# A change to a kernel

A Trainium2 kernel in raw Bass. Each change is traced through the code before it is run; then its result is given, and at the end why.

## The inputs

From the reference program:

~~~python
D_MODEL = 1024
BATCH = 1
SEQ = 512
DEPTH = 2
EPS = 1e-6
ROPE_THETA = 500000.0
Q_BLOCK = 128
D_FF = 2816
NEG_BIG = -1e30
FORCE_SCORE = 1e9
A_HEADS = 6
A_Q_RANK = 192
A_KV_RANK = 128
A_NOPE = 64
A_ROPE = 32
A_V = 64
B_HEADS = 6
B_KV_GROUPS = 2
B_HPG = B_HEADS // B_KV_GROUPS
B_DH = 64
B_ROT = B_DH // 4
CMP_LEN = 32
CMP_STRIDE = 16
SLC_LEN = 64
SLC_TOPN = 16
WINDOW = 512
C_HEADS = 4
C_DH = 32
C_ROT = C_DH // 4
MIX_WIDTH = A_HEADS * A_V + B_HEADS * B_DH + C_HEADS * 2 * C_DH
A_COLS = A_Q_RANK + A_KV_RANK + A_ROPE
B_COLS = B_HEADS * B_DH + 6 * B_KV_GROUPS * B_DH + 3 * B_HEADS
C_COLS = 3 * C_HEADS * 2 * C_DH
IN_COLS = A_COLS + B_COLS + C_COLS
DEPTH_2 = 1
D_MIX = D_MODEL
ATTN_HEAD_DIM = 64
ATTN_HEADS = (D_MIX // 2) // ATTN_HEAD_DIM
ATTN_WIDTH = ATTN_HEADS * ATTN_HEAD_DIM
DILATED_PATTERNS = ((128, 1), (512, 4), (2048, 16))
ALIBI_MAX_BIAS = 8.0
HGRN_KEY_DIM = 128
HGRN_VAL_DIM = 128
HGRN_HEADS = (D_MIX - ATTN_WIDTH) // HGRN_VAL_DIM
def setup_inputs(seed=0):
    out = dict(first_inputs(seed))
    for name, value in second_inputs(seed + 1).items():
        if name != "x":
            out[name + "_2"] = value
    return out
def setup_inputs(seed=0):
    import zlib
    import numpy as np
    out = dict(_drawn_inputs(seed))
    spreads = {}
    factors = {'ffn1_norm': 3.199,
     'mla_q_norm': 8.0,
     'mla_kv_norm': 5.676,
     'nsa_pe_k': 7.491,
     'diff_lk2': 2.71,
     'diff_sub_norm': 3.958,
     'ffn2_norm': 3.801,
     'norm1_w_2': 3.356,
     'attn_q_norm_w_2': 7.552,
     'attn_k_norm_w_2': 8.0,
     'hgrn_lb_fwd_2': 7.317,
     'hgrn_lb_bwd_2': 8.0,
     'hgrn_out_norm_w_2': 5.171,
     'norm2_w_2': 4.223}
    for name, (base, spread) in spreads.items():
        noise = np.random.default_rng([zlib.crc32(name.encode()), seed]).standard_normal(out[name].shape)
        drawn = base * np.exp(spread * noise) if base else spread * noise
        out[name] = jnp.asarray(drawn.astype(out[name].dtype))
    for name, factor in factors.items():
        out[name] = (out[name] * factor).astype(out[name].dtype)
    return out
~~~

## The kernel

This version passes the check below. Parts that the changes do not touch are left out, as marked.

~~~python
import math
import numpy as np
import concourse.bass as bass
from concourse import mybir
F32 = mybir.dt.float32
F32R = mybir.dt.float32r
BF16 = mybir.dt.bfloat16
I32 = mybir.dt.int32
ALU = mybir.AluOpType
ACT = mybir.ActivationFunctionType
AX = mybir.AxisListType
P = 128
D = 1024
T = 512
LAYERS = 2
KC = D // P
NT = T // P
D_FF = 2816
FFN_ITEMS = D_FF // P
EPS = 1e-6
THETA = 500000.0
NEG = -1e30
A_HEADS, A_QR, A_NOPE, A_ROPE = 6, 192, 64, 32
# ... lines 24 to 27 left out
CMP_LEN, CMP_STRIDE = 32, 16
N_CMP = (T - CMP_LEN) // CMP_STRIDE + 1
# ... lines 30 to 46 left out
MIX_ITEMS = 13
# ... lines 48 to 57 left out
COL_SUB = 96
# ... lines 59 to 63 left out
N_ROWS = ROW_OUT + H_DK + 32
C_ID, C_BLK, C_TRI = 0, 128, 256
# ... lines 66 to 81 left out
    for at, period, first, half in ((C_RA, P, 64, 16), (C_RB, 64, 0, 8), (C_RC, 32, 0, 4)):
# ... lines 83 to 87 left out
        last = np.arange(N_CMP) * CMP_STRIDE + CMP_LEN - 1
        c[:, C_CMP + i * N_CMP:C_CMP + (i + 1) * N_CMP] = np.where(last[None] <= (i * P + p)[:, None], 0, NEG)
    c[:, C_ROWM] = p >= CMP_LEN - 1
    for n, (period, first, rot) in enumerate(((P, 64, A_ROPE), (64, 0, B_ROT), (32, 0, C_ROT))):
# ... lines 92 to 97 left out
    mult = np.zeros(dist.shape)
# ... lines 99 to 109 left out
class Count:
    def __init__(self):
        self.at, self.own, self.reg, self.rate, self.mark = {}, {}, None, {}, {}
# ... lines 113 to 117 left out
    def next(self, sem, n=1, lag=0):
        self.at[sem.name] = self.at.get(sem.name, 0) + n
        return self.value(sem, self.at[sem.name] - lag)
    def skip(self, sem, n=1):
        self.at[sem.name] = self.at.get(sem.name, 0) + n
    def one(self, sem, n=1):
        self.own[sem.name] = self.own.get(sem.name, 0) + n
        return n
    def made(self, sem, lag=0):
        return self.value(sem, self.own.get(sem.name, 0) - lag)
# ... lines 128 to 137 left out
def program(nc, ffn_w, mix_w, second_w, moe_w, x_in, pos_in, cols_in, rows_in, const_in, const2_in, out):
# ... lines 139 to 154 left out
    rows = sb("rows", N_ROWS)
# ... lines 156 to 159 left out
    rms = sb("rms", T)
# ... lines 161 to 167 left out
    bank = [banks[:, b] for b in range(8)]
    def new(*names):
        made = [nc.alloc_semaphore(n) for n in names]
        return made if len(names) > 1 else made[0]
# ... lines 172 to 181 left out
    hid_ready, turned, gu_high = new("hid_ready", "turned", "gu_high")
    down_high_ready, x_high, x_split, cleared, rest_split, y_high, aff_copied = new("down_high_ready", "x_high", "x_split", "cleared", "rest_split", "y_high", "aff_copied")
    piece_high, piece_split = new("piece_high", "piece_split")
    prod_ready, taken_act, taken_dve = new("prod_ready", "taken_act", "taken_dve")
    rot_ready, cos_done, rope_done = new("rot_ready", "cos_done", "rope_done")
    fold_ready, fold_copied, fold_split = new("fold_ready", "fold_copied", "fold_split")
# ... lines 188 to 194 stand in the diff
    keys_ready, diag_mm, diag_put, head_mm, head_out = new("keys_ready", "diag_mm", "diag_put", "head_mm", "head_out")
    logit_ready, logit_max, logit_exp, aff_ready = new("logit_ready", "logit_max", "logit_exp", "aff_ready")
    affT_ready, slotT_ready, slot_ready = new("affT_ready", "slotT_ready", "slot_ready")
# ... lines 198 to 202 left out
    cst = lambda at, n=1, r=slice(0, P): const[r, at:at + n]
    ident = cst(C_ID, P)
    ident16, tri16 = mask16[:, 0:P], mask16[:, P:2 * P]
    cmp16 = lambda i: mask16[:, 2 * P + i * N_CMP:2 * P + (i + 1) * N_CMP]
    col = lambda at, r=slice(0, P): cols[r, at:at + 1]
# ... lines 208 to 210 left out
    QB, KB = chunks(9728, 3), chunks(11264, 4)
    VB = view(13312, NT * 256, a=NT)
    GATE = view(14336, NT * 18, a=NT)
    KCMP, VCMP, HID = view(14408, N_CMP), view(14440, 2 * 64, a=2), view(14568, 2 * N_CMP, a=2)
    QC, KCc = chunks(14640, 2), chunks(15664, 2)
    VC = view(16688, NT * 256, a=NT)
    assert 16688 + 1024 <= 18432
    LAM, CB = small[:, 0:4], small[:, 4:8]
# ... lines 219 to 222 left out
    MIXED_HI, MIXED_LO = h_lo, h_hi
# ... lines 224 to 232 left out
    TURN, VALUES = 3, 4
# ... lines 234 to 287 left out
        return dict(terms=terms, p0=p0, rows=rows_, n=n, dst=dst, scale=scale, need=need, free=free, add=add, piece=piece)
    FRESH_HI = rounded("fresh_hi", "mix", 14336, 4096).rearrange("p (b n) -> p b n", b=2)
    def piece(item, at, width, c0, n, jobs, fresh=2, turns=2):
        cut = lambda a: a[:, item % SLOTS, 0:KC * width].rearrange("p (k n) -> p k n", k=KC)[:, :, c0:c0 + n]
# ... lines 292 to 299 left out
    def feats(outs, v_hi=h_hi, v_lo=h_lo, add=False):
        return lambda hi, lo: [job([t for k in range(KC) for t in in_parts(hi[:, k, c:c + p0 + m], lo[:, k, c:c + p0 + m], v_hi[:, k, :], v_lo[:, k, :])],
                                   p0, m, T, dst, scale, add=add) for c, m, dst, p0, scale in outs]
# ... lines 303 to 311 left out
    def pieces(plan, width, item, at, fresh=2, turns=2):
# ... lines 313 to 333 left out
        r, at = [], 0
# ... lines 335 to 351 left out
    def project_out(b, hi=MIXED_HI, lo=MIXED_LO):
        r, at = [], 0
        for n, width in enumerate((384, 384, 256)):
            plan = [(c, min(256, width - c), feats([(P * j, P, x[:, 3 * n + c // P + j], 0, None) for j in range(min(2, (width - c) // P))],
                                                   hi, lo, add=True)) for c in range(0, width, 256)]
# ... lines 357 to 359 left out
    def project_second(b):
# ... lines 361 to 363 left out
        r, at = [], 0
        for n in range(11):
            if n < 6:
                plan = [(0, 256, toks(256, [tok[n][:, i] for i in range(NT)])), (256, 128, take(1))]
            else:
                plan = [(0, 256, take(2))] + ([(256, 128, take(1))] if n < 10 else [])
            r += pieces(plan, 384 if n < 10 else 256, b + n, at, turns=3)
# ... lines 371 to 407 stand in the diff
            for m in (2 * n, 2 * n + 1):
                s = slice(64 * (m % 2), 64 * (m % 2) + 64)
# ... lines 410 to 424 stand in the diff
        return [dict(src=[x[:, k] for k in range(KC)], dst=[h[:, k] for k in range(KC)], gain=[col(at + k) for k in range(KC)],
                     rows=[P] * KC, ones=ones, width=D)]
    def norm_final():
        return [dict(norm_x(COL_FINAL)[0], dst=[x[:, k] for k in range(KC)])]
    def norm_mla(l):
        a = COL_MLAQ + 2 * l
        return [dict(src=[CQ[:, 0], CQ[0:64, 1]], dst=[CQ[:, 0], CQ[0:64, 1]], gain=[col(a), col(a + 1, slice(0, 64))],
                     rows=[P, 64], ones=ones, width=A_QR),
# ... lines 433 to 462 left out
    per_layer = 2 * FFN_ITEMS + MIX_ITEMS
# ... lines 464 to 469 left out
    def release(sem_, n):
        counts[sem_.name] = counts.get(sem_.name, 0) + n
# ... lines 472 to 488 left out
    def _(sp):
# ... lines 490 to 497 left out
        def load_loop(n, src, trips):
            with sp.Fori(1, 1 + trips) as i:
                for r in range(SLOTS):
                    done, v = released[n + r]
                    each = released[n + r + 1][1] - v
                    sp.wait_ge(done, (i - 1) * (SLOTS * each) + v)
# ... lines 504 to 517 left out
        for r in range(SECOND_ITEMS):
            if r == 12:
                sp.wait_ge(attended, LAYERS + 1)
# ... lines 521 to 534 left out
        sp.wait_ge(down_used, LAYERS * 2 * FFN_ITEMS * KC + (N_EXPERTS // 2) * KC)
# ... lines 536 to 538 left out
    def _(pool):
# ... lines 540 to 549 left out
        def low_parts():
            for k in range(KC):
                pool.wait_ge(high_ready, c.next(high_ready))
                pool.tensor_tensor(h_lo[:, k], prob[:, k % 2], h_hi[:, k].bitcast(F32), ALU.subtract).then_inc(low_ready, 1)
        def gemm(jobs, parts):
            for n, q in enumerate([j["piece"] for j in jobs if j["piece"]]):
                if n == 1:
                    parts()
                pool.wait_ge(piece_high, c.next(piece_high))
                pool.tensor_tensor(q["lo"], q["raw"], q["hi"].bitcast(F32), ALU.subtract).then_inc(piece_split, 1)
        def transposed(raw, hi, lo):
# ... lines 561 to 569 stand in the diff
                    by = 2 * (a % 4) + e
                    pool.tensor_scalar(v, v, RDEN[:, by:by + 1], u["gate"][e][i] if u["gate"][e] else 1.0, ALU.mult, ALU.mult).then_inc(scaled_ready, 1)
        def mixed_parts():
            transposed(lambda q: h[:, q] if q < 4 else OT[:, q], lambda q: OT_HI[:, q], lambda q: OT_LO[:, q])
        def ffn(base, norm_stage=False):
            def up_low(n):
                w, s = ring[:, (base + n) % SLOTS, 0:2048], W_UP[:, n % 2]
                pool.wait_ge(w_high, c.next(w_high))
                pool.tensor_tensor(s[:, 1], w, s[:, 0].bitcast(F32), ALU.subtract).then_inc(up_split, 1)
            def down_low(n):
                w, s = ring[:, (base + n) % SLOTS, 2048:3072], W_DOWN[:, n % 2]
                pool.wait_ge(w_high, c.next(w_high))
                pool.tensor_tensor(s[:, 1], w, s[:, 0].bitcast(F32), ALU.subtract).then_inc(down_split, 1)
# ... lines 583 to 601 left out
        for l in range(LAYERS):
# ... lines 603 to 605 left out
            gemm(project_one(b + FFN_ITEMS), low_parts)
# ... lines 607 to 609 left out
            for m in range(A_HEADS):
                pool.tensor_copy(KA[64:96, m], KPE[64:96, 0])
# ... lines 612 to 618 stand in the diff
            ffn(b + FFN_ITEMS + MIX_ITEMS)
        pool.dma_start(table[:, 0:N_CONST2], const2_in).then_inc(second_in, 16)
        pool.wait_ge(second_in, 16)
# ... lines 622 to 628 stand in the diff
            for d in range(2):
                pool.wait_ge(scan_ready, c.next(scan_ready))
                pool.wait_ge(decay_ready, c.next(decay_ready, 0))
                pool.tensor_tensor(pair(DD[d][:, 0], NT), BC[d][:, :, P:P + 1].to_broadcast([P, NT, P]),
                                   cum(d), ALU.subtract).then_inc(diff_ready, 1)
        total_less_cum()
        for m in range(H_HEADS):
            pool.wait_ge(head_mm, c.next(head_mm, 1, lag=1))
            pool.memset(AT, 0.0).then_inc(keys_ready, 1)
            pool.tensor_tensor(KSUM, pair(K2[0][:, m], NT), pair(K2[1][:, m], NT), ALU.add).then_inc(keys_ready, 1)
            for n, w in enumerate(LEVELS):
                for d in range(2):
                    if n == 0:
                        pool.wait_ge(fac_ready, c.next(fac_ready))
                    pool.wait_ge(decay_ready, c.next(decay_ready, 1, lag=4))
                    v = cum(d).rearrange("p i (j w) -> p i j w", w=2 * w)
                    r = w if d else w - 1
                    pool.tensor_tensor(DD[d][:, n % 2].rearrange("p (i j w) -> p i j w", i=NT, w=2 * w), v,
                                       v[:, :, :, r:r + 1].to_broadcast([P, NT, 64 // w, 2 * w]), ALU.subtract).then_inc(diff_ready, 1)
# ... lines 648 to 661 left out
        def moe_step(n, last=False):
            if not last or n + 4 < 16:
# ... lines 664 to 667 left out
                pool.tensor_tensor(lo[:, 1024:POOL_COLS], w[:, 1024:POOL_COLS], hi[:, 1024:POOL_COLS], ALU.subtract).then_inc(up_split, 1)
# ... lines 669 to 679 left out
    def _(act):
# ... lines 681 to 684 left out
        def up_high(base, n):
            arrived(base + n)
            act.activation(W_UP[:, n % 2, 0], ring[:, (base + n) % SLOTS, 0:2048], ACT.Copy).then_inc(w_high, 1)
        def down_high(base, n):
            act.wait_ge(down_ready, c.next(down_ready, KC, lag=2 * KC))
            act.activation(W_DOWN[:, n % 2, 0], ring[:, (base + n) % SLOTS, 2048:3072], ACT.Copy).then_inc(w_high, 1)
        def norm(groups, split=False, after=None, splits=()):
            for g in groups:
# ... lines 693 to 701 left out
                act.activation(rms, rms, ACT.Sqrt).then_inc(rms_ready, 1)
            for k in range(KC if split else 0):
                act.wait_ge(normed, c.next(normed))
                act.activation(h_hi[:, k], prob[:, k % 2], ACT.Copy).then_inc(high_ready, 1)
# ... lines 706 to 709 left out
        def highs(jobs):
            todo = [j["piece"] for j in jobs if j["piece"]]
            def high():
                if todo:
# ... lines 714 to 717 left out
                    act.activation(q["hi"], q["raw"], ACT.Copy).then_inc(piece_high, 1)
# ... lines 719 to 733 left out
        def transposed(dst, high=None):
            for q in range(len(dst)):
# ... lines 736 to 739 left out
                act.activation(dst[q], src, ACT.Copy).then_inc(fold_copied, 1)
        def project_mixed(jobs):
            high = highs(jobs)
            high()
            for q in range(4):
                act.activation(OT_HI[:, q], h[:, q], ACT.Copy).then_inc(fold_copied, 1)
# ... lines 746 to 748 left out
        def ffn(base):
            def silu(n):
                act.wait_ge(gu_ready, c.next(gu_ready, lag=2))
# ... lines 752 to 764 left out
            for n in range(SLOTS * (FFN_TRIPS + 1), FFN_ITEMS):
                silu(n)
                if n + 2 < FFN_ITEMS:
# ... lines 768 to 779 stand in the diff
                        n, by = u["tiles"][e][i]["n"], 2 * (a % 4) + e
                        src = PROBS[:, a % 4, e, 0:n] if u["bias"] is not None else SCORES[a % 2][:, e, 0:n]
# ... lines 782 to 811 stand in the diff
        for n in range(3):
            for q in range(2):
# ... lines 814 to 816 left out
        for l in range(LAYERS):
# ... lines 818 to 832 left out
            act.activation(LAM[:, 0:2], LAM[:, 0:2], ACT.Exp).then_inc(for_dve, 1)
# ... lines 834 to 837 left out
            for part in range(2):
                for g in range(B_GROUPS):
                    s = slice(64 * g, 64 * g + 64)
                    act.wait_ge(cmp_bias, c.next(cmp_bias))
# ... lines 842 to 848 stand in the diff
            high()
            high()
# ... lines 851 to 853 left out
            c.skip(down_used, (FFN_ITEMS - 1) * KC)
        norm(norm_final(), after=down_used)
        jobs = project_second(base_second)
        high = highs(jobs)
        norm(norm_x(COL_N1), split=True, after=normed, splits=(high, high))
        gemm(jobs, high, ahead=True)
# ... lines 860 to 866 stand in the diff
        for d in range(2):
            act.activation(K2[d], Z[d], ACT.Sigmoid, scale=-1.0).then_inc(step_act, c.one(step_act))
# ... lines 869 to 886 left out
        for m in range(H_HEADS):
            for n, w in enumerate(LEVELS):
                for d in range(2):
# ... lines 890 to 892 left out
                    act.wait_ge(lvl_ready, c.next(lvl_ready, 1, lag=4))
# ... lines 894 to 896 left out
                if n == 0:
                    for d in range(2):
                        act.wait_ge(off_ready, c.next(off_ready))
                        act.activation(AO[d][:, 0:3].rearrange("p i n -> p (i n)"), bank[4 * d][:, 0:384], ACT.Copy)
                        act.activation(AO[d][:, 3:6].rearrange("p i n -> p (i n)"), bank[4 * d + 1][:, 0:384],
                                       ACT.Copy).then_inc(off_copied, 1)
# ... lines 903 to 905 left out
            act.activation(OH[:, :, P * m:P * m + P], bank[7].rearrange("p (i n) -> p i n", i=NT),
                           ACT.Copy).then_inc(head_out, 1)
# ... lines 908 to 911 left out
        norm(norm_x(COL_N2), after=taken_dve)
# ... lines 913 to 923 left out
        def tokens_high(e, slot):
            act.activation(XP[e][:, 0], XIN[:, :, slot], ACT.Copy).then_inc(x_high, 1)
        def moe_gate_high(n):
            act.wait_ge(moe_in[n % MOE_SLOTS], c.next(moe_in[n % MOE_SLOTS], 16))
            act.activation(MOE_UP_HI[:, n % 2, 0:1024], MOE_SLOT[n % MOE_SLOTS][:, 0:1024], ACT.Copy).then_inc(w_high, 1)
        def moe_up_high(n):
            act.activation(MOE_UP_HI[:, n % 2, 1024:2048], MOE_SLOT[n % MOE_SLOTS][:, 1024:2048], ACT.Copy).then_inc(w_high, 1)
# ... lines 931 to 935 left out
        def moe_step(n, i, first=False, last=False):
# ... lines 937 to 974 left out
    def _(pe):
        c = Count()
        mm = nc.tensor.matmul
# ... lines 978 to 991 left out
        def gemm(jobs, split=True, parts=None):
            for n, j in enumerate(jobs):
# ... lines 994 to 999 left out
                if split:
                    taken = (taken_act, taken_dve)[n % 2]
                    pe.wait_ge(taken, c.next(taken, 1, lag=2))
                else:
                    pe.wait_ge(taken_dve, c.next(taken_dve, 1, lag=4))
# ... lines 1005 to 1010 left out
        def transposed(src, of=range(KC)):
            c.skip(fold_copied, KC - len(of))
            for q in of:
                pe.wait_ge(fold_copied, c.next(fold_copied, 1, lag=2))
# ... lines 1015 to 1017 left out
        def ropes(list_):
            for n, (X, R, cos, sin) in enumerate(list_):
                pe.wait_ge(rope_done, c.next(rope_done, 1, lag=4))
                p0, r = X.start_partition(), X.shape[0]
                mm(bank[n % 4][p0:p0 + r, :], R, X, start=True, stop=True).then_inc(rot_ready, 1)
        def ffn(base):
# ... lines 1024 to 1036 left out
            def down(n):
# ... lines 1038 to 1040 left out
                for q in range(KC):
                    pe.wait_ge(down_used, c.next(down_used, 1, lag=4))
                    mm(bank[4 + q % 4], w[:, 0, P * q:P * q + P], g[:, 1], start=True, stop=False)
                    mm(bank[4 + q % 4], w[:, 0, P * q:P * q + P], g[:, 0], start=False, stop=False)
                    mm(bank[4 + q % 4], w[:, 1, P * q:P * q + P], g[:, 0], start=False, stop=True).then_inc(down_ready, 1)
# ... lines 1046 to 1053 left out
                    down(r)
                c.looped(FFN_TRIPS)
            for n in range(SLOTS * (FFN_TRIPS + 1), FFN_ITEMS):
# ... lines 1057 to 1068 stand in the diff
                    pe.wait_ge(probs_ready, max(exps + 2 * (a - 1), 0))
                sides = [t[i] for t in u["tiles"]]
                n, o = sides[0]["n"], SCORES[a % 2]
                wide = 256 if sides[0]["q"].shape[0] <= 64 else T
                for c0 in range(0, n, wide):
                    for e, t in enumerate(sides):
                        c1 = min(c0 + wide, n)
                        last = mm(o[:, e, c0:c1], t["q"], t["k"][:, c0:c1], start=c0 == 0, stop=True, skip_group_check=True)
                for e, t in enumerate(sides):
                    if t["mask"] is not None:
                        m, at = t["mask"]
                        last = mm(o[:, e, at:at + m.shape[1]], ident16, m, start=False, stop=True, skip_group_check=True)
# ... lines 1081 to 1087 stand in the diff
                        last = nc.tensor.transpose(bank[2 + e][0:t["rows"], P * j:P * j + P],
# ... lines 1089 to 1119 stand in the diff
            ffn(b)
            b += FFN_ITEMS
            norm(norm_x(COL_MIX + 8 * l), into=bank[0])
# ... lines 1123 to 1145 left out
            for g in range(B_GROUPS):
                s = slice(64 * g, 64 * g + 64)
                mm(bank[4][s, 64:64 + N_CMP], w[0][s, 2048:2112], HID[s, 0], start=True, stop=True)
# ... lines 1149 to 1155 stand in the diff
            norm(norm_x(COL_FFN2 + 8 * l))
            ffn(b + MIX_ITEMS)
        norm(norm_final(), into=bank[0])
        norm(norm_x(COL_N1))
        gemm(project_second(base_second), parts=low_ready)
        meet(pe, c, "pe")
# ... lines 1162 to 1168 stand in the diff
        for m in range(H_HEADS):
            for d in range(2):
                pe.wait_ge(qk_ready, c.next(qk_ready))
                pe.wait_ge(off_copied, c.next(off_copied, 0))
                pe.wait_ge(lvl_put, c.next(lvl_put, 0))
                for n, (I, J) in enumerate(PAIRS[d]):
# ... lines 1175 to 1177 left out
            for n, w in enumerate(LEVELS):
                for d in range(2):
# ... lines 1180 to 1182 left out
                    pe.wait_ge(lvl_put, c.next(lvl_put, 1, lag=4))
# ... lines 1184 to 1193 left out
            pe.wait_ge(head_out, c.next(head_out, 1, lag=1))
# ... lines 1195 to 1240 left out
        def moe_step(n, i, first=False, last=False):
            j = n + 2
            if not last or j < 16:
# ... lines 1244 to 1251 left out
                for k in range(KC):
                    mm(o, xs[:, 1, k], hi[:, k], start=k == 0, stop=False)
                    mm(o, xs[:, 0, k], hi[:, k], start=False, stop=False)
                    done = mm(o, xs[:, 0, k], lo[:, k], start=False, stop=k == KC - 1)
# ... lines 1256 to 1263 left out
            if n >= 0:
# ... lines 1265 to 1268 left out
                for s in range(2):
# ... lines 1270 to 1272 left out
                    done = mm(bank[3 + s], g[:, 0], lo[:, w], start=False, stop=n == 15)
# ... lines 1274 to 1286 left out
    def _(dve):
        c = Count()
        V = nc.vector
# ... lines 1290 to 1312 left out
        def norm(groups, split=False, sums=bank[7]):
            for g in groups:
                dve.wait_ge(sq_used, c.next(sq_used, len(g["src"])))
                dve.wait_ge(normed, c.made(normed))
                V.tensor_scalar(rms, sums, 1.0 / g["width"], EPS, ALU.mult, ALU.add).then_inc(ms_ready, 1)
                dve.wait_ge(rms_ready, c.next(rms_ready))
                step(V.reciprocal(rms, rms))
                for k, (s, o, gain, r) in enumerate(zip(g["src"], g["dst"], g["gain"], g["rows"])):
                    if split:
                        o = prob[:, k % 2]
                        dve.wait_ge(low_ready, c.next(low_ready, lag=2))
                    V.scalar_tensor_tensor(o, s, gain, rms[0:r, :], ALU.mult, ALU.mult).then_inc(normed, c.one(normed))
# ... lines 1325 to 1338 left out
        def ropes(list_):
            for n, (X, R, cos, sin) in enumerate(list_):
# ... lines 1341 to 1345 left out
                V.tensor_tensor(X, X, t, ALU.add).then_inc(rope_done, c.one(rope_done))
        def hidden_parts(n):
# ... lines 1348 to 1351 left out
            V.tensor_tensor(g[:, 1], GU[:, n % 2], g[:, 0].bitcast(F32), ALU.subtract).then_inc(gu_ready, c.one(gu_ready))
        def add_down(scale):
            for q in range(KC):
                dve.wait_ge(down_ready, c.next(down_ready))
                dve.wait_ge(down_used, c.made(down_used, lag=KC - 1))
                V.scalar_tensor_tensor(x[:, q], bank[4 + q % 4], scale, x[:, q], ALU.mult, ALU.add).then_inc(down_used, c.one(down_used))
        def ffn():
# ... lines 1359 to 1366 left out
                for r in range(SLOTS):
                    both(r)
                c.looped(FFN_TRIPS)
# ... lines 1370 to 1380 stand in the diff
                    if i == 0:
                        for e in range(2):
                            step(V.scalar_tensor_tensor(HB[:, e], table[:, C2_DIST:C2_DIST + 896], -(2.0 ** -(u["bias"] + e + 1)),
                                                        table[:, C2_MULT:C2_MULT + 896], ALU.mult, ALU.add))
                    at = 384 - P * i
                    dve.wait_ge(pT_ready, max(turns + 2 * (a - 3), 0))
# ... lines 1387 to 1389 left out
                    step(V.scalar_tensor_tensor(src[:, 1], SCORES[a % 2][:, 1], E_DH ** -0.5, HB[:, 1, at:at + T], ALU.mult, ALU.add))
                else:
                    dve.wait_ge(scores_ready, c.next(scores_ready))
                V.tensor_reduce(NM[:, 2 * (a % 2):2 * (a % 2) + 2], src, AX.X, ALU.max, negate=True).then_inc(max_ready, 1)
            def reciprocal(a):
                dve.wait_ge(probs_ready, c.next(probs_ready, 2))
# ... lines 1396 to 1444 stand in the diff
            step(V.tensor_tensor(sqv.rearrange("p (i m n) -> p i m n", i=NT, m=heads), v, v, ALU.mult))
            step(V.tensor_reduce(MS16, sqv.rearrange("p (a n) -> p a n", n=n), AX.X, ALU.add))
            V.tensor_scalar(MS16, MS16, 1.0 / n, EPS, ALU.mult, ALU.add).then_inc(for_act, 1)
# ... lines 1448 to 1457 left out
        for l in range(LAYERS):
            lam_init = 0.8 - 0.6 * math.exp(-0.3 * l)
# ... lines 1460 to 1468 left out
            V.tensor_reduce(LAM[:, 0:2], lp.rearrange("p (a n) -> p a n", a=2), AX.X, ALU.add).then_inc(for_act, 1)
# ... lines 1470 to 1484 left out
                    V.tensor_copy(CB[s, part:part + 1], bank[4 + 2 * part + g][s, 32:33]).then_inc(cmp_bias, 1)
            dve.wait_ge(cmp_ready, c.next(cmp_ready))
            V.tensor_copy(KCMP, bank[4][:, 64:64 + N_CMP])
# ... lines 1488 to 1494 stand in the diff
            ffn()
        norm(norm_final(), sums=bank[0])
        norm(norm_x(COL_N1), split=True)
        gemm(project_second(0))
# ... lines 1499 to 1505 stand in the diff
        step(V.tensor_scalar(LBT, LBT, 1.0, None, ALU.add))
        step(V.reciprocal(LB, LBT))
        step(V.tensor_scalar(OMLB, LB, -1.0, 1.0, ALU.mult, ALU.add))
# ... lines 1509 to 1524 left out
        for m in range(H_HEADS):
# ... lines 1526 to 1538 left out
            def product(n, d):
# ... lines 1540 to 1542 left out
                left, right = (q, k[d]) if d else (k[d], q)
                V.tensor_tensor(o[0], halves(left, w)[0], e[0], ALU.mult)
                V.tensor_tensor(o[1], halves(right, w)[1], e[1], ALU.mult).then_inc(lvl_ready, 1)
            def put(n, d):
# ... lines 1547 to 1549 left out
                mask = table[:, at:at + 64].bitcast(I32).rearrange("p (j w) -> p j w", w=w)
# ... lines 1551 to 1629 left out
        def moe_step(n, i, first=False, last=False):
# ... lines 1631 to 1670 left out
def kernel(**inputs):
# ... lines 1672 to 1709 left out
        mixes.append(items([tiled(v) for v in parts] + [mla] + phi + by_columns(wo)))
# ... lines 1711 to 1726 left out
    for l in range(LAYERS):
        cols[:, COL_SUB + l] = np.tile(a["diff_sub_norm"][l], 2)
# ... lines 1729 to 1751 left out
~~~

## The check

Each version is built for the chip and then run in the instruction-level simulator with its race detector on. The run must end, and the outputs must be finite and agree with the reference within bounds. A version can fail by a data race, a semaphore race, a deadlock, NaN or inf, wrong values, a read of memory that it has not written, or a refusal by the build. The simulator fills memory that was never written with NaN and refuses most reads of bytes that still belong to an earlier tile.

## Change 1, to the kernel above

~~~diff
--- before.py
+++ after.py
@@ -188,7 +188,8 @@
     cmp_ready, cmp_bias, cmp_hid = new("cmp_ready", "cmp_bias", "cmp_hid")
     scores_ready, max_ready, probs_ready = new("scores_ready", "max_ready", "probs_ready")
     den_ready, scaled_ready, pT_ready, pT_copied = new("den_ready", "scaled_ready", "pT_ready", "pT_copied")
-    pv_ready, o_high, o_done, attended = new("pv_ready", "o_high", "o_done", "attended")
+    pv_ready, o_high, attended = new("pv_ready", "o_high", "attended")
+    o_done = new("o_done0", "o_done1")
     o_raw, o_squared, o_sums, o_mean, o_root, o_normed = new("o_raw", "o_squared", "o_sums", "o_mean", "o_root", "o_normed")
     scan_ready, fac_ready, qk_ready, off_ready, off_copied = new("scan_ready", "fac_ready", "qk_ready", "off_ready", "off_copied")
     diff_ready, decay_ready, lvl_ready, lvl_mm, lvl_put = new("diff_ready", "decay_ready", "lvl_ready", "lvl_mm", "lvl_put")
@@ -371,37 +372,49 @@
             at += len(plan)
         return r
     def two(sides, to, first=True, last=True, gate=(None, None), bias=None):
-        return dict(tiles=[t for t, _ in sides], vs=[v for _, v in sides], to=to, first=first, last=last, gate=gate, bias=bias, at=0)
-    def in_order(pairs):
+        return dict(tiles=[t for t, _ in sides], vs=[v for _, v in sides], to=to, first=first, last=last, gate=gate, bias=bias)
+    def one_by_one(pairs):
         at = -1
         for u in pairs:
             at += u["first"]
-            u["at"] = at
-        return pairs
+            u["bank"], u["turn"] = at % 2, at // 2
+        return [(u, i) for u in pairs for i in range(NT)]
+    def side_by_side(left, right):
+        for n, stream in enumerate((left, right)):
+            turn = -1
+            for u in stream:
+                turn += u["first"]
+                u["bank"], u["turn"] = n, turn
+        steps = [[(u, i) for u in stream for i in range(NT)] for stream in (left, right)]
+        return [st for two_ in zip(*steps) for st in two_]
     def causal(q, k, v):
         return [dict(q=q[:, i * P:(i + 1) * P], k=k[:, 0:(i + 1) * P], n=(i + 1) * P, mask=(tri16, i * P),
                      blocks=i + 1, rows=P) for i in range(NT)], [v(j) for j in range(NT)]
-    def mixer_pairs():
-        r = []
+    def mixer_steps():
+        r, side, rest = [], [], []
         for n in range(C_HEADS // 2):
             for comp in range(2):
                 sides = []
                 for m in (2 * n, 2 * n + 1):
                     s = slice(64 * (m % 2) + 32 * comp, 64 * (m % 2) + 32 * comp + 32)
                     sides.append(causal(QC[s, n], KCc[s, n], lambda j, m=m: VC[:, j, 64 * m:64 * m + 64]))
-                r.append(two(sides, 6 + n, comp == 0, comp == 1, ([LAM[:, 3:4]] * NT,) * 2 if comp else (None, None)))
+                side.append(two(sides, 6 + n, comp == 0, comp == 1, ([LAM[:, 3:4]] * NT,) * 2 if comp else (None, None)))
         for j in range(B_HPG):
             gates = lambda w: [[GATE[:, i, 3 * (g * B_HPG + j) + w:3 * (g * B_HPG + j) + w + 1] for i in range(NT)] for g in range(B_GROUPS)]
             half = [slice(64 * g, 64 * g + 64) for g in range(B_GROUPS)]
-            r.append(two([([dict(q=QB[s, j, i * P:(i + 1) * P], k=KCMP[s, :], n=N_CMP, mask=(cmp16(i), 0), blocks=1, rows=N_CMP)
+            rest.append(two([([dict(q=QB[s, j, i * P:(i + 1) * P], k=KCMP[s, :], n=N_CMP, mask=(cmp16(i), 0), blocks=1, rows=N_CMP)
                             for i in range(NT)], [VCMP[0:N_CMP, g, :]]) for g, s in enumerate(half)], 3 + j, True, False, gates(0)))
             for w in (1, 2):
-                r.append(two([causal(QB[s, j], KB[s, 1 + w], lambda t, g=g, w=w: VB[:, t, 128 * (w - 1) + 64 * g:128 * (w - 1) + 64 * g + 64])
+                rest.append(two([causal(QB[s, j], KB[s, 1 + w], lambda t, g=g, w=w: VB[:, t, 128 * (w - 1) + 64 * g:128 * (w - 1) + 64 * g + 64])
                               for g, s in enumerate(half)], 3 + j, False, w == 2, gates(w)))
         for n in range(A_HEADS // 2):
             r.append(two([causal(QA[0:96, m], KA[0:96, m], lambda j, m=m: VA[:, j, 64 * m:64 * m + 64]) for m in (2 * n, 2 * n + 1)], n))
-        return in_order(r)
-    def dilated_pairs():
+        steps = side_by_side(side, r + rest[0:1])
+        later = one_by_one(rest)[NT:]
+        for u in rest:
+            u["bank"], u["turn"] = 1 - u["bank"], u["turn"] + (2 if u["bank"] else 3)
+        return steps + later
+    def dilated_steps():
         r = []
         for n in range(E_HEADS // 2):
             sides = []
@@ -410,15 +423,17 @@
                 sides.append(([dict(q=QD[s, n, i * P:(i + 1) * P], k=KD[s, n], n=T, mask=None, blocks=NT, rows=P) for i in range(NT)],
                               [VD[:, j, 64 * m:64 * m + 64] for j in range(NT)]))
             r.append(two(sides, n, bias=2 * n))
-        return in_order(r)
+        return one_by_one(r)
     def turned_keys(slot):
         return ring[:, slot % SLOTS, :].rearrange("p (b e n) -> p b e n", b=3, e=2)
-    def pairs_done(pairs, a, lag):
+    def pairs_done(steps, a, lag):
         n = a - lag - VALUES
-        done = n >= 0 and n % NT == NT - 1 and n // NT < len(pairs)
-        return pairs[n // NT] if done and pairs[n // NT]["last"] else None
-    def normed_pairs(pairs, a, lag):
-        u = pairs_done(pairs, a, lag)
+        if n < 0 or n >= len(steps):
+            return None
+        u, i = steps[n]
+        return u if u["last"] and i == NT - 1 else None
+    def normed_pairs(steps, a, lag):
+        u = pairs_done(steps, a, lag)
         return u if u is not None and u["to"] >= 6 else None
     HB = view(16384, 2 * 896, a=2)
     def norm_x(at):
@@ -561,9 +576,8 @@
             for q in range(KC):
                 pool.wait_ge(fold_copied, c.next(fold_copied))
                 pool.tensor_tensor(lo(q), raw(q), hi(q).bitcast(F32), ALU.subtract).then_inc(fold_split, 1)
-        def attention(pairs):
-            for a in range(NT * len(pairs)):
-                u, i = pairs[a // NT], a % NT
+        def attention(steps):
+            for a, (u, i) in enumerate(steps):
                 pool.wait_ge(den_ready, c.next(den_ready))
                 for e in range(2):
                     v = PROBS[:, a % 4, e, 0:u["tiles"][e][i]["n"]]
@@ -612,7 +626,7 @@
             meet(pool, c, "pool")
             ropes(ropes_mla())
             meet(pool, c, "pool")
-            attention(mixer_pairs())
+            attention(mixer_steps())
             meet(pool, c, "pool")
             gemm(project_out(b + FFN_ITEMS + 10), lambda: None)
             ffn(b + FFN_ITEMS + MIX_ITEMS, norm_stage=True)
@@ -622,7 +636,7 @@
         gemm(project_second(base_second), low_parts)
         meet(pool, c, "pool")
         meet(pool, c, "pool")
-        attention(dilated_pairs())
+        attention(dilated_steps())
         for stage in ("attention", "gates"):
             meet(pool, c, "pool")
         def total_less_cum():
@@ -768,12 +782,11 @@
                     up_high(base, n + 2)
                 if n + 1 < FFN_ITEMS:
                     down_high(base, n + 1)
-        def attention(pairs, PT):
-            steps = NT * len(pairs)
+        def attention(steps, PT):
             turns, sums = c.at.get(pT_ready.name, 0), c.at.get(pv_ready.name, 0)
-            for a in range(steps + VALUES + 9):
-                if a < steps:
-                    u, i = pairs[a // NT], a % NT
+            for a in range(len(steps) + VALUES + 9):
+                if a < len(steps):
+                    u, i = steps[a]
                     act.wait_ge(max_ready, c.next(max_ready))
                     act.wait_ge(pT_ready, max(turns + 2 * (a - 3), 0))
                     for e in range(2):
@@ -782,30 +795,30 @@
                         act.activation(PROBS[:, a % 4, e, 0:n], src, ACT.Exp, bias=NM[:, 2 * (a % 2) + e:2 * (a % 2) + e + 1],
                                        accum_out=DEN[:, by:by + 1]).then_inc(probs_ready, 1)
                 t = a - TURN
-                if 0 <= t < steps and pairs[t // NT]["bias"] is not None:
+                if 0 <= t < len(steps) and steps[t][0]["bias"] is not None:
                     act.wait_ge(pT_ready, turns + 2 * t + 2)
                     act.wait_ge(pv_ready, max(sums + t - 2, 0))
                     act.activation(PT[:, t % 3], banks[:, 2:4], ACT.Copy).then_inc(pT_copied, 1)
-                u = pairs_done(pairs, a, 1)
+                u = pairs_done(steps, a, 1)
                 if u:
-                    act.wait_ge(pv_ready, sums + NT * (pairs.index(u) + 1))
-                    o = bank[4 + u["at"] % 2]
+                    act.wait_ge(pv_ready, sums + a - VALUES)
+                    o = bank[4 + u["bank"]]
                     if u["bias"] is not None:
-                        act.activation(h[:, u["to"]], o, ACT.Copy).then_inc(o_done, 1)
+                        act.activation(h[:, u["to"]], o, ACT.Copy).then_inc(o_done[u["bank"]], 1)
                     elif u["to"] >= 6:
                         act.wait_ge(o_raw, c.next(o_raw))
                         act.activation(QC[:, u["to"] - 6], KCc[:, u["to"] - 6], ACT.Square).then_inc(o_squared, 1)
                     else:
                         act.activation(MIXED_HI[:, u["to"]], o, ACT.Copy).then_inc(o_high, 1)
-                if normed_pairs(pairs, a, 5):
+                if normed_pairs(steps, a, 5):
                     act.wait_ge(o_mean, c.next(o_mean))
                     act.activation(rms, rms, ACT.Sqrt).then_inc(o_root, 1)
-                u = normed_pairs(pairs, a, 7)
+                u = normed_pairs(steps, a, 7)
                 if u:
                     act.wait_ge(o_normed, c.next(o_normed))
                     act.activation(MIXED_HI[:, u["to"]], KCc[:, u["to"] - 6], ACT.Copy).then_inc(o_high, 1)
-            c.skip(pT_ready, 2 * steps)
-            c.skip(pv_ready, steps)
+            c.skip(pT_ready, 2 * len(steps))
+            c.skip(pv_ready, len(steps))
         def root(v):
             act.wait_ge(for_act, c.next(for_act))
             act.activation(v, v, ACT.Sqrt).then_inc(for_dve, 1)
@@ -842,7 +855,7 @@
                     act.activation(HID[s, part], bank[4 + 2 * part + g][s, 0:N_CMP], ACT.Silu,
                                    bias=CB[s, part:part + 1]).then_inc(cmp_hid, 1)
             meet(act, c, "act")
-            attention(mixer_pairs(), turned_keys(b + 13))
+            attention(mixer_steps(), turned_keys(b + 13))
             meet(act, c, "act")
             jobs = project_out(b + 10)
             high = highs(jobs)
@@ -860,7 +873,7 @@
         meet(act, c, "act")
         norm(norm_heads())
         meet(act, c, "act")
-        attention(dilated_pairs(), turned_keys(2))
+        attention(dilated_steps(), turned_keys(2))
         meet(act, c, "act")
         act.wait_ge(for_act, c.next(for_act))
         act.activation(LBT, LBT, ACT.Exp).then_inc(for_dve, 1)
@@ -1057,12 +1070,11 @@
                 if n + 1 < FFN_ITEMS:
                     up(n + 1)
                 down(n)
-        def attention(pairs, PT):
-            steps = NT * len(pairs)
-            exps, maxima, freed = (c.at.get(v.name, 0) for v in (probs_ready, max_ready, o_done))
+        def attention(steps, PT):
+            exps, maxima, *freed = (c.at.get(v.name, 0) for v in (probs_ready, max_ready, *o_done))
             copies = c.at.get(pT_copied.name, 0)
             def scores(a):
-                u, i = pairs[a // NT], a % NT
+                u, i = steps[a]
                 if u["bias"] is not None:
                     pe.wait_ge(max_ready, max(maxima + a - 1, 0))
                 else:
@@ -1081,7 +1093,7 @@
                 last.then_inc(scores_ready, 1)
             def turn(a):
                 for e in range(2):
-                    t = pairs[a // NT]["tiles"][e][a % NT]
+                    t = steps[a][0]["tiles"][e][steps[a][1]]
                     pe.wait_ge(pT_copied, copies + a)
                     pe.wait_ge(scaled_ready, c.next(scaled_ready))
                     for j in range(t["blocks"]):
@@ -1089,31 +1101,32 @@
                                                    PROBS[:, a % 4, e, P * j:P * j + t["rows"]], ident)
                     last.then_inc(pT_ready, 1)
             def values(a):
-                u, i = pairs[a // NT], a % NT
-                t, o = u["tiles"][0][i], bank[4 + u["at"] % 2]
+                u, i = steps[a]
+                t, o = u["tiles"][0][i], bank[4 + u["bank"]]
                 pe.wait_ge(pT_copied, copies + a + 1)
                 if u["first"] and i == 0:
-                    pe.wait_ge(o_done, max(freed + u["at"] - 1, 0))
+                    pe.wait_ge(o_done[u["bank"]], freed[u["bank"]] + u["turn"])
                 for j in range(t["blocks"]):
                     for e in range(2):
                         last = mm(o[64 * e:64 * e + 64, P * i:P * i + P], u["vs"][e][j], PT[0:t["rows"], a % 3, e, P * j:P * j + P],
                                   start=u["first"] and i == 0 and j == 0, stop=True, skip_group_check=True)
                 last.then_inc(pv_ready, 1)
-            for a in range(steps + VALUES + 9):
-                if a < steps:
+            for a in range(len(steps) + VALUES + 9):
+                if a < len(steps):
                     scores(a)
-                if 0 <= a - TURN < steps:
+                if 0 <= a - TURN < len(steps):
                     turn(a - TURN)
-                if 0 <= a - VALUES < steps:
+                if 0 <= a - VALUES < len(steps):
                     values(a - VALUES)
-                u = normed_pairs(pairs, a, 3)
+                u = normed_pairs(steps, a, 3)
                 if u:
                     pe.wait_ge(o_squared, c.next(o_squared))
-                    mm(bank[4 + u["at"] % 2], cst(C_BLK, P), QC[:, u["to"] - 6], start=True, stop=True).then_inc(o_sums, 1)
-            c.skip(probs_ready, 2 * steps)
-            c.skip(max_ready, steps)
-            c.skip(pT_copied, steps)
-            c.skip(o_done, 1 + pairs[-1]["at"])
+                    mm(bank[4 + u["bank"]], cst(C_BLK, P), QC[:, u["to"] - 6], start=True, stop=True).then_inc(o_sums, 1)
+            c.skip(probs_ready, 2 * len(steps))
+            c.skip(max_ready, len(steps))
+            c.skip(pT_copied, len(steps))
+            for n in range(2):
+                c.skip(o_done[n], sum(u["last"] and i == 0 and u["bank"] == n for u, i in steps))
         for l in range(LAYERS):
             b = l * per_layer
             norm(norm_x(COL_FFN1 + 8 * l), into=bank[0])
@@ -1149,7 +1162,7 @@
                 last = mm(bank[5 + g][0:N_CMP, 64:128], HID[s, 1], w[1][s, 2048:2112], start=True, stop=True)
             last.then_inc(cmp_ready, 1)
             meet(pe, c, "pe")
-            attention(mixer_pairs(), turned_keys(b + 13))
+            attention(mixer_steps(), turned_keys(b + 13))
             pe.drain().then_inc(attended, 1)
             meet(pe, c, "pe")
             gemm(project_out(b + 10), split=False)
@@ -1162,7 +1175,7 @@
         norm(norm_heads())
         keep_warm(8)
         meet(pe, c, "pe")
-        attention(dilated_pairs(), turned_keys(2))
+        attention(dilated_steps(), turned_keys(2))
         pe.drain().then_inc(attended, 1)
         meet(pe, c, "pe")
         meet(pe, c, "pe")
@@ -1370,11 +1383,10 @@
             for n in range(SLOTS * (FFN_TRIPS + 1), FFN_ITEMS - 1):
                 both(n)
             add_down(0.5)
-        def attention(pairs, PT, factor=1.0, gain=None):
-            steps = NT * len(pairs)
+        def attention(steps, PT, factor=1.0, gain=None):
             sums, turns = c.at.get(pv_ready.name, 0), c.at.get(pT_ready.name, 0)
             def maximum(a):
-                u, i = pairs[a // NT], a % NT
+                u, i = steps[a]
                 n = u["tiles"][0][i]["n"]
                 src = SCORES[a % 2][:, :, 0:n]
                 if u["bias"] is not None:
@@ -1396,49 +1408,48 @@
                 both = slice(2 * (a % 4), 2 * (a % 4) + 2)
                 V.reciprocal(RDEN[:, both], DEN[:, both]).then_inc(den_ready, 1)
             def copied(a):
-                t = pairs[a // NT]["tiles"][0][a % NT]
-                if pairs[a // NT]["bias"] is not None:
+                t = steps[a][0]["tiles"][0][steps[a][1]]
+                if steps[a][0]["bias"] is not None:
                     return
                 dve.wait_ge(pT_ready, turns + 2 * a + 2)
                 dve.wait_ge(pv_ready, max(sums + a - 2, 0))
                 V.tensor_copy(PT[0:t["rows"], a % 3, :, 0:P * t["blocks"]], banks[0:t["rows"], 2:4, 0:P * t["blocks"]]).then_inc(pT_copied, 1)
-            def result(u):
-                o = bank[4 + u["at"] % 2]
+            def result(u, a):
+                o = bank[4 + u["bank"]]
                 if u["bias"] is not None:
                     return
                 if u["to"] >= 6:
-                    dve.wait_ge(pv_ready, sums + NT * (pairs.index(u) + 1))
+                    dve.wait_ge(pv_ready, sums + a - VALUES)
                     V.tensor_copy(KCc[:, u["to"] - 6], o).then_inc(o_raw, 1)
                 else:
                     dve.wait_ge(o_high, c.next(o_high))
-                    V.tensor_tensor(MIXED_LO[:, u["to"]], o, MIXED_HI[:, u["to"]].bitcast(F32), ALU.subtract).then_inc(o_done, 1)
-            for a in range(steps + VALUES + 9):
-                if a < steps:
+                    V.tensor_tensor(MIXED_LO[:, u["to"]], o, MIXED_HI[:, u["to"]].bitcast(F32), ALU.subtract).then_inc(o_done[u["bank"]], 1)
+            for a in range(len(steps) + VALUES + 9):
+                if a < len(steps):
                     maximum(a)
-                if 0 <= a - 1 < steps:
+                if 0 <= a - 1 < len(steps):
                     reciprocal(a - 1)
-                if 0 <= a - TURN < steps:
+                if 0 <= a - TURN < len(steps):
                     copied(a - TURN)
-                u = pairs_done(pairs, a, 1)
+                u = pairs_done(steps, a, 1)
                 if u:
-                    result(u)
-                u = normed_pairs(pairs, a, 4)
+                    result(u, a)
+                u = normed_pairs(steps, a, 4)
                 if u:
                     dve.wait_ge(o_sums, c.next(o_sums))
-                    V.tensor_scalar(rms, bank[4 + u["at"] % 2], 1.0 / (64 * factor ** 2), EPS / factor ** 2, ALU.mult, ALU.add).then_inc(o_mean, 1)
-                    c.skip(o_done)
-                u = normed_pairs(pairs, a, 6)
+                    V.tensor_scalar(rms, bank[4 + u["bank"]], 1.0 / (64 * factor ** 2), EPS / factor ** 2, ALU.mult, ALU.add).then_inc(o_mean, 1)
+                u = normed_pairs(steps, a, 6)
                 if u:
                     dve.wait_ge(o_root, c.next(o_root))
                     step(V.reciprocal(rms, rms))
                     raw = KCc[:, u["to"] - 6]
                     V.scalar_tensor_tensor(raw, raw, gain, rms, ALU.mult, ALU.mult).then_inc(o_normed, 1)
-                u = normed_pairs(pairs, a, 8)
+                u = normed_pairs(steps, a, 8)
                 if u:
                     dve.wait_ge(o_high, c.next(o_high))
-                    V.tensor_tensor(MIXED_LO[:, u["to"]], KCc[:, u["to"] - 6], MIXED_HI[:, u["to"]].bitcast(F32), ALU.subtract).then_inc(o_done, 1)
-            c.skip(pT_ready, 2 * steps)
-            c.skip(pv_ready, steps)
+                    V.tensor_tensor(MIXED_LO[:, u["to"]], KCc[:, u["to"] - 6], MIXED_HI[:, u["to"]].bitcast(F32), ALU.subtract).then_inc(o_done[u["bank"]], 1)
+            c.skip(pT_ready, 2 * len(steps))
+            c.skip(pv_ready, len(steps))
         def head_norm(col0, heads, n, gain, factor, gate=None):
             v = OH[:, :, col0:col0 + heads * n].rearrange("p i (m n) -> p i m n", m=heads)
             sqv = SUBSQ[:, 0:NT * heads * n]
@@ -1488,7 +1499,7 @@
             for g in range(B_GROUPS):
                 V.tensor_copy(VCMP[0:N_CMP, g], bank[5 + g][0:N_CMP, 64:128])
             meet(dve, c, "dve")
-            attention(mixer_pairs(), turned_keys(l * per_layer + FFN_ITEMS + 13), 1.0 - lam_init, col(COL_SUB + l))
+            attention(mixer_steps(), turned_keys(l * per_layer + FFN_ITEMS + 13), 1.0 - lam_init, col(COL_SUB + l))
             meet(dve, c, "dve")
             gemm(project_out(0), split=False)
             norm(norm_x(COL_FFN2 + 8 * l), split=True)
@@ -1499,7 +1510,7 @@
         meet(dve, c, "dve")
         norm(norm_heads())
         meet(dve, c, "dve")
-        attention(dilated_pairs(), turned_keys(2))
+        attention(dilated_steps(), turned_keys(2))
         meet(dve, c, "dve")
         V.tensor_tensor(LBT, cols[:, COL_LB + 8:COL_LB + 16], cols[:, COL_LB:COL_LB + 8], ALU.subtract).then_inc(for_act, 1)
         dve.wait_ge(for_dve, c.next(for_dve))
~~~

### Trace

1. The hunks, in the diff's order.
 - Semaphores: `o_done` becomes a list of two, `o_done0` and `o_done1`.
 - `two`, `in_order`: `u["at"]` gives way to `u["bank"]` and `u["turn"]`. `one_by_one` and `side_by_side` return a flat list of `(u, i)` steps.
 - `mixer_steps`: C pairs go to `side`, B pairs to `rest`, A pairs to `r`. It interleaves `side` with `r + rest[0:1]`, then appends the remaining B steps.
 - `pairs_done`, `normed_pairs`: they look a step up in the flat list.
 - Pool: `attention` enumerates the steps.
 - ACT: the `pv_ready` threshold becomes `sums + a - VALUES`, the bank is `4 + u["bank"]`, and the biased case increments a per-bank semaphore.
 - PE: `freed` is a list, `values` waits on `o_done[u["bank"]]`, and the norm matmul goes to `bank[4 + u["bank"]]`.
 - DVE: `result(u, a)`, increments on `o_done[u["bank"]]`, and the DVE's `c.skip(o_done)` is gone.
 - Call sites take `mixer_steps()` and `dilated_steps()`.

2. Schedule. With `C_HEADS = 4`, `side` holds 4 units (n=0 comp 0, n=0 comp 1, n=1 comp 0, n=1 comp 1), so 16 steps. `A_HEADS // 2` is 3, so the right stream is 3 A units plus the first compressed B unit, also 16 steps. `zip(*steps)` loses nothing. Left step s lands at index 2s and right step s at 2s+1, giving 32 steps.

3. Banks and turns. `turn += u["first"]` gives the left units turns 0, 0, 1, 1 on bank 0, which is `bank[4]`. The right units get 0, 1, 2, 3 on bank 1. Then `one_by_one(rest)` sets at = 0, 1, 2 for j = 0, 1, 2, hence banks 0, 1, 0 and turns 0, 0, 1. Does the last loop read `bank` after flipping it? No: the right-hand tuple is evaluated first. The results are j=0: bank 1, turn 3; j=1: bank 0, turn 2; j=2: bank 1, turn 4. Bank 0 therefore has turns 0 to 2 and bank 1 turns 0 to 4, with no gap and with j=0 keeping its turn 3.

4. Totals at the end. `sum(u["last"] and i == 0 and u["bank"] == n ...)` counts 3 on bank 0 (two C groups, j=1) and 5 on bank 1 (three A, j=0, j=2). Each group increments once, so the layer bases agree.

5. `sums + a - VALUES` replaces the unit index. `pairs_done(steps, a, 1)` has n = a-1-4, so the value is sums + n + 1, the count after step n. For n = 7, loop 12, it is 8. That is the right count.

6. Are QC and KCc overwritten while still needed? Group n=0 ends at index 14, so DVE copies into `KCc[:, 0]` at loop 19 after `pv_ready` reaches 15. All scores that read chunk 0 are at indices up to 14, and later C scores read chunk 1. No overlap follows.

7. Right stream, bank 5. The A unit 0 occupies indices 1, 3, 5, 7. Unit 1 starts at index 9, and `values(9)` runs at loop 13 waiting for `o_done[1]` of 1. ACT and DVE free it at loop 12 through `o_high` and the `MIXED_LO` subtraction, needing only `pv_ready` 8, which PE issued by loop 11. DVE's loop 12 also needs `scores(12)`, issued on PE in loop 12. This wait is met, though PE stalls there.

8. Left stream, bank 4. The first group (to = 6) ends at left step 7, index 14. The next group starts at left step 8, index 16, with `first` true and turn 1. PE reaches `values(16)` when `a - VALUES` is 16, at loop 20, and executes `pe.wait_ge(o_done[u["bank"]], freed[u["bank"]] + u["turn"])`. In layer 0 this is `o_done0 >= 1`.

9. Who makes that first increment? The group has `to` = 6, so `result` only does `V.tensor_copy(KCc[:, u["to"] - 6], o).then_inc(o_raw, 1)`, and the `o_done` increment is the DVE line under `normed_pairs(steps, a, 8)`, at loop 14+4+8 = 26. The chain back from it is as follows.
 - DVE loop 26 waits on `o_high`, which ACT makes at lag 7, loop 25.
 - ACT loop 25 waits on `o_normed`, made by DVE at loop 24.
 - DVE loop 24 waits on `o_root`, made by ACT at loop 23.
 - ACT loop 23 waits on `o_mean`, made by DVE at loop 22.
 - DVE loop 22 waits on `o_sums`, made by PE under `normed_pairs(steps, a, 3)`: n = a-7 = 14, so loop 21.

10. Can PE issue the `o_sums` matmul before the blocked wait? Inside a loop PE runs `scores`, `turn`, `values`, then the norm matmul. The matmul for index 14 belongs to loop 21, and the wait stands in loop 20. PE's instruction stream is in order: the Trainium skill's TensorE page lets only weight loads be pulled ahead, while matmuls start in program order. The wait cannot be passed.

11. Could something else raise `o_done0` first? The printed increments are DVE `result` for `to` < 6, the DVE lag-8 line, and ACT for biased units. On bank 0 the first unit with `to` < 6 is j=1, far later than index 16. Biased units exist only in `dilated_steps`, after both layers. A `freed` base of 0 in layer 0 rests on no earlier attention having run. Nothing closes the cycle.

12. Why did the former order escape? There group 0 ended at step 7 and its bank was first reused at step 16, loop 20, while its `o_sums` was issued at loop 14. Strict alternation left a whole group between uses. Now one bank holds consecutive C groups only two steps apart, and the norm tail needs PE seven loops after the group's last step.

13. The remaining places. `dilated_steps` alternates banks with turns 0, 0, 1, 1 and has no norm tail, so its waits mirror the old ones. `o_high` is shared by two kinds of result: ACT makes it first at loops 12, 20, 25 and 28, and DVE consumes it first at 12, 20, 26 and 28, in the same order. Bank 4 is read by DVE at loop 19 while PE's `values(15)` writes bank 5, so no collision appears before the stall.

14. Forecast: in the first layer's mixer attention PE should stop in loop 20 on `o_done0 >= 1`, which depends on PE's own matmul of loop 21. This holds on every schedule, and no race or wrong read is seen to come earlier. A deadlock is expected.

Verdict before the run: it deadlocks (chance of passing: 3 in 100).

### Result

The version deadlocked.

~~~text
DeadlockException: Deadlock detected!
simulate(): machine quiescent with 39 timeline(s) still parked — deadlock:
  core 0 I-178: parked on SemWait { wait: SyncWait { sync_type: semaphore, id: 173, ant_name: Some("attended"), wait_mode: sem_ge_imm, wait_value: Some(1), wait_reg: None }, receive_overhead_ns: 0 }
  core 0 I-19420: parked on SemWait { wait: SyncWait { sync_type: semaphore, id: 164, ant_name: Some("scores_ready"), wait_mode: sem_ge_imm, wait_value: Some(22), wait_reg: None }, receive_overhead_ns: 7 }
  core 0 I-2580: parked on SemWait { wait: SyncWait { sync_type: semaphore, id: 165, ant_name: Some("max_ready"), wait_mode: sem_ge_imm, wait_value: Some(22), wait_reg: None }, receive_overhead_ns: 4 }
  core 0 I-7459: parked on SemWait { wait: SyncWait { sync_type: semaphore, id: 174, ant_name: Some("o_done0"), wait_mode: sem_ge_imm, wait_value: Some(1), wait_reg: None }, receive_overhead_ns: 29 }
[cut]
~~~

## Trying a fix

Steps 8 to 10 of the trace found this fault. `o_done0` >= 1 is the wait of `values(16)`. `scores_ready` 22 and `max_ready` 22 belong to step 21, whose scores PE never reaches. A repair that only reorders the steps must keep at least eight indices between a normed group's last step and the next first step on its bank.

~~~diff
--- before.py
+++ after.py
@@ -387,5 +387,7 @@
                 u["bank"], u["turn"] = n, turn
         steps = [[(u, i) for u in stream for i in range(NT)] for stream in (left, right)]
-        return [st for two_ in zip(*steps) for st in two_]
+        a, b = steps
+        woven = lambda l, r: [st for two_ in zip(l, r) for st in two_]
+        return woven(a[:2 * NT], b[:2 * NT]) + b[2 * NT:4 * NT] + woven(a[2 * NT:], b[4 * NT:])
     def causal(q, k, v):
         return [dict(q=q[:, i * P:(i + 1) * P], k=k[:, 0:(i + 1) * P], n=(i + 1) * P, mask=(tri16, i * P),
@@ -410,8 +412,8 @@
         for n in range(A_HEADS // 2):
             r.append(two([causal(QA[0:96, m], KA[0:96, m], lambda j, m=m: VA[:, j, 64 * m:64 * m + 64]) for m in (2 * n, 2 * n + 1)], n))
-        steps = side_by_side(side, r + rest[0:1])
-        later = one_by_one(rest)[NT:]
-        for u in rest:
-            u["bank"], u["turn"] = 1 - u["bank"], u["turn"] + (2 if u["bank"] else 3)
+        steps = side_by_side(side, r + rest[0:3])
+        later = one_by_one(rest[3:])
+        for u in rest[3:]:
+            u["bank"], u["turn"] = 1 - u["bank"], u["turn"] + (2 if u["bank"] else 4)
         return steps + later
     def dilated_steps():
~~~

C group 0 ends at index 14 and group 1 starts at 24, so `values(24)` in loop 28 follows the loop 26 increment. Group 1 ends at 38, and bank 0 is next taken at 52. Totals stay 3 and 5. The new risk is back-to-back groups on bank 1, as at 15/16 and 39/40. There PE's `scores` and `turn` precede the wait and feed that loop's ACT and DVE work, so it closes. Left-out buffer layouts are the remaining doubt. Chance of passing: 87 in 100.

The patched version passed the check.

The run confirms that the patch cures the fault. It also bears out the back-to-back reuses of bank 1 (15/16, 19/20, 39/40) and the totals 3 and 5. The patched version was not run on a chip. In it the third A unit and the first compressed B unit run alone at indices 16 to 23, and the j = 0 and j = 1 groups share bank 1. No other place to mend shows.

## Why change 1 failed

The rule comes from the code: a wait must not precede, on the same engine, an instruction that the awaited increment needs. For a normed group whose last step is n, the increment stands in DVE loop n + 12, behind `maximum(n + 12)`, which needs PE's `scores(n + 12)`. PE waits in loop m + 4 to reuse the bank at index m, after that loop's scores, so m must be at least n + 8. Moving the `o_sums` matmul alone ahead of the wait would not do. Before the change, alternate `at % 2` banks gave n = 7 and m = 16.

A chip would hang too: the wait is unsatisfiable, and the Trainium skill's TensorE page has matmuls start in program order.

The trace in hindsight. Steps 8 to 10 decided it, and they hold. Step 12 names the norm matmul as the tail's need from PE; the scores that DVE needs first, up to its lag-8 line, set the wider gap that a repair by reordering the steps must leave. The message also shows that step 7's wait for `o_done[1]` was met. Whatever lies after loop 20 of the first attention, `dilated_steps` in step 13 included, was not reached in the failing version; the patched version ran it and passed. No second fault showed.

To carry over. When attention steps are reordered, find for each accumulator bank the place in PE's instruction stream where PE waits to reuse it and the place where PE issues the last instruction its release needs, the norm matmul and the scores that DVE takes first included. The second must come first; it may stand earlier in the same loop, as at 15/16.
